# A change to a kernel

A Trainium2 kernel in raw Bass. Each change is traced through the code before it is run; then its result is given, and at the end why.

## The inputs

From the reference program:

~~~python
D_MODEL = 1024
BATCH = 1
SEQ = 256
DEPTH = 1
A_HEADS = 8
A_HEAD_DIM = 64
A_WIDTH = A_HEADS * A_HEAD_DIM
DILATED_PATTERNS = ((128, 1), (512, 4), (2048, 16))
BAND_BLOCK = 128
B_HEADS = 4
QK_NOPE_DIM = 128
QK_ROPE_DIM = 64
QK_HEAD_DIM = QK_NOPE_DIM + QK_ROPE_DIM
V_HEAD_DIM = 128
Q_LORA_RANK = 256
KV_LORA_RANK = 256
B_WIDTH = B_HEADS * V_HEAD_DIM
ROPE_THETA = 10000.0
Q_BLOCK = 128
MIX_WIDTH = A_WIDTH + B_WIDTH
IN_PROJ_WIDTH = 3 * A_WIDTH + Q_LORA_RANK + KV_LORA_RANK + QK_ROPE_DIM
NUM_BUCKETS = 32
MAX_DISTANCE = 2048
N_EXPERTS = 32
TOP_K = 4
D_FF = D_MODEL
SWIGLU_LIMIT = 7.0
SWIGLU_ALPHA = 1.702
EXPERT_BLOCK = 256
RMS_EPS = 1e-6
kernel_name = 'hybrid_dilated_mla_moe_block'
_drawn_inputs = setup_inputs
def setup_inputs(seed: int = 0) -> dict:
    key = jax.random.key(seed)
    ks = jax.random.split(key, 20)
    f32 = jnp.float32
    def nrm(k, shape, scale):
        return jax.random.normal(k, shape, f32) * scale
    def gain(k, shape):
        return 1.0 + 0.02 * jax.random.normal(k, shape, f32)
    L = DEPTH
    return {
        'x': nrm(ks[0], (BATCH, SEQ, D_MODEL), 1.0),
        'attn_norm_g': gain(ks[1], (L, D_MODEL)),
        'w_in': nrm(ks[2], (L, D_MODEL, IN_PROJ_WIDTH), D_MODEL ** -0.5),
        'a_q_norm_g': gain(ks[3], (L, A_HEAD_DIM)),
        'a_k_norm_g': gain(ks[4], (L, A_HEAD_DIM)),
        'rel_bias': nrm(ks[5], (NUM_BUCKETS, A_HEADS), 0.5),
        'q_a_norm_g': gain(ks[6], (L, Q_LORA_RANK)),
        'w_q_b': nrm(ks[7], (L, Q_LORA_RANK, B_HEADS * QK_HEAD_DIM), Q_LORA_RANK ** -0.5),
        'kv_a_norm_g': gain(ks[8], (L, KV_LORA_RANK)),
        'w_kv_b': nrm(ks[9], (L, KV_LORA_RANK, B_HEADS * (QK_NOPE_DIM + V_HEAD_DIM)), KV_LORA_RANK ** -0.5),
        'b_q_norm_g': gain(ks[10], (L, QK_HEAD_DIM)),
        'b_k_norm_g': gain(ks[11], (L, QK_HEAD_DIM)),
        'w_out': nrm(ks[12], (L, MIX_WIDTH, D_MODEL), MIX_WIDTH ** -0.5),
        'ffn_norm_g': gain(ks[13], (L, D_MODEL)),
        'router_w': nrm(ks[14], (L, D_MODEL, N_EXPERTS), D_MODEL ** -0.5),
        'router_b': nrm(ks[15], (L, N_EXPERTS), 0.01),
        'w_gate_up': nrm(ks[16], (L, N_EXPERTS, D_MODEL, 2 * D_FF), D_MODEL ** -0.5),
        'b_gate_up': nrm(ks[17], (L, N_EXPERTS, 2 * D_FF), 0.02),
        'w_down': nrm(ks[18], (L, N_EXPERTS, D_FF, D_MODEL), D_FF ** -0.5),
        'b_down': nrm(ks[19], (L, N_EXPERTS, D_MODEL), 0.02),
    }
def setup_inputs(seed=0):
    import zlib
    import numpy as np
    out = dict(_drawn_inputs(seed))
    spreads = {}
    factors = {'attn_norm_g': 3.108,
     'a_q_norm_g': 2.935,
     'a_k_norm_g': 6.662,
     'q_a_norm_g': 4.427,
     'b_q_norm_g': 3.984,
     'b_k_norm_g': 4.424,
     'b_gate_up': 5.194,
     'b_down': 21.341,
     'kv_a_norm_g': 3.209,
     'ffn_norm_g': 2.863,
     'router_b': 10.185}
    for name, (base, spread) in spreads.items():
        noise = np.random.default_rng([zlib.crc32(name.encode()), seed]).standard_normal(out[name].shape)
        drawn = base * np.exp(spread * noise) if base else spread * noise
        out[name] = jnp.asarray(drawn.astype(out[name].dtype))
    for name, factor in factors.items():
        out[name] = (out[name] * factor).astype(out[name].dtype)
    return out
~~~

## The kernel

This version passes the check below. Parts that the changes do not touch are left out, as marked.

~~~python
from contextlib import ExitStack
import numpy as np
import concourse.bass as bass
from concourse import mybir
F32 = mybir.dt.float32
BF16 = mybir.dt.bfloat16
I32 = mybir.dt.int32
ALU = mybir.AluOpType
ACT = mybir.ActivationFunctionType
AX = mybir.AxisListType.X
P = 128
SEQ, D = 256, 1024
TT = SEQ // P
KD = D // P
HALF = 512
# ... lines 16 to 22 left out
EXPERTS, TOP_K, FF = 32, 4, 1024
LIMIT, ALPHA = 7.0, 1.702
EPS = 1e-6
BUCKETS, MAX_DIST = 32, 2048
NEG = -1e30
LOW = -3e38
SLOT = 64
MAX_MORE = 16
MORE = MAX_MORE + 2
SLOTS = EXPERTS + MORE
GAIN_DMAS = 9
# ... lines 34 to 40 stand in the diff
    causal = np.concatenate([np.zeros((P, P)), np.where(k <= q, 0.0, NEG)], 1).astype(np.float32)
    inv = (np.float32(10000.0) ** (-np.arange(0, ROPE, 2, dtype=np.float32) / np.float32(ROPE))).astype(np.float32)
# ... lines 43 to 56 left out
    onehot = (bucket[None, :] == np.arange(BUCKETS)[:, None]).astype(np.float32)
# ... lines 58 to 61 left out
class Steps:
    def __init__(self, sem, names):
        self.sem, self.names, self.next = sem, list(names), 0
        assert len(set(self.names)) == len(self.names)
    def at(self, name):
        return self.names.index(name) + 1
    def done(self, name, instruction):
        assert self.names[self.next] == name, (self.names[self.next], name)
        self.next += 1
        instruction.then_inc(self.sem, 1)
def layer_kernel(nc, x, attn_norm_g, w_in, a_q_norm_g, a_k_norm_g, rel_bias, q_a_norm_g, w_q_b, kv_a_norm_g,
                 w_kv_b, b_q_norm_g, b_k_norm_g, w_out, ffn_norm_g, router_w, router_b, w_gate_up, b_gate_up,
                 w_down, b_down, c_all, c_rel, out):
    with ExitStack() as ctx:
        def sb(name, shape, dt=F32):
            return ctx.enter_context(nc.sbuf_tensor(name, shape, dt))
# ... lines 78 to 81 left out
        GU = [ring[:, b * KD * 2 * FF:(b + 1) * KD * 2 * FF].rearrange("p (k n) -> p k n", k=KD) for b in range(2)]
        DN = dring[:, :].rearrange("p (k n) -> p k n", k=KD)
        xs = sb("xs", [P, TT, D])
        hn = sb("hn", [P, TT, D])
        mt = sb("mt", [P, 7168])
# ... lines 87 to 93 left out
        gk_rope = sb("gk_rope", [P, ROPE])
        router_bias = sb("router_bias", [P, EXPERTS])
# ... lines 96 to 102 stand in the diff
        rs1 = short[:, 768:1024].rearrange("p (h r) -> p h r", h=B_HEADS)
# ... lines 104 to 107 left out
        turns = sb("turns", [1, 2], I32)
# ... lines 109 to 112 left out
        ident = cut(ca, c0, P); c0 += P
        iota = cut(ca, c0, 64); c0 += 64
        before = cut(ca, c0, P); c0 += P
        ones = cut(ca, c0, P); c0 += P
# ... lines 117 to 180 left out
        n_m1 = scut(TT)
        gain_a, gain_b = scut(1), scut(1)
        cnt, extra, cum = scut(1), scut(1), scut(1)
# ... lines 184 to 189 left out
        pos = rcut(TT * EXPERTS).rearrange("p (t e) -> p t e", t=TT)
        gate = rcut(TT * EXPERTS).rearrange("p (t e) -> p t e", t=TT)
        slot_first = rcut(SLOTS)
        rel_pos = [rcut(TT) for _ in range(2)]
        slot_gate = [rcut(TT) for _ in range(2)]
        R = sqw
        lg = R[:, 0:80].rearrange("p (t e) -> p t e", t=TT)
        rep = R[:, 80:160].rearrange("p (t e) -> p t e", t=TT)
        m8 = R[:, 160:176].rearrange("p (t e) -> p t e", t=TT)
        top4 = R[:, 176:192].rearrange("p (t e) -> p t e", t=TT)
        mask = R[:, 192:256].rearrange("p (t e) -> p t e", t=TT)
        ex = R[:, 256:320].rearrange("p (t e) -> p t e", t=TT)
        table_in = R[0:EXPERTS, 320:320 + 3 * MORE]
        tdist = R[0:EXPERTS, 400:400 + MORE]
        tlow = R[0:EXPERTS, 440:440 + MORE]
        table = R[:, 480:480 + 3 * MORE]
        pairs = R[:, 560:561]
        PAIR = 2 * SLOT
# ... lines 208 to 218 stand in the diff
        y_banks = bank[4:8]
        y_acc = [y_banks[0:2], y_banks[2:4]]
        jobs = [("gA", "dve", "gA")]
# ... lines 222 to 238 left out
        jobs += [("vA0", "dve", "vA0"), ("vB0", "dve", "vB0")]
# ... lines 240 to 255 stand in the diff
                     + ["pK0", "pK1"]
# ... lines 257 to 259 left out
                     + [f"{n}{t}" for t in range(2) for n in ("tnk", "trq", "trk", "tak")]
# ... lines 261 to 268 stand in the diff
                    + [f"{n}{t}" for t in range(2) for n in ("tnq", "taq")]
# ... lines 270 to 289 stand in the diff
        st_out = sem("st_out")
        gu_loaded = [[sem(f"gu_loaded{b}{c}") for c in range(NCHUNK)] for b in range(2)]
        dn_loaded = [sem(f"dn_loaded{c}") for c in range(DCHUNK)]
        gu_used, dn_used = sem("gu_used"), sem("dn_used")
        select_steps, sel_ready, onehot_ready = sem("select_steps"), sem("sel_ready"), sem("onehot_ready")
        xet_done, xet_ready = sem("xet_done"), sem("xet_ready")
# ... lines 296 to 299 left out
        y_ready, y_final, out_ready = sem("y_ready"), sem("y_final"), sem("out_ready")
# ... lines 301 to 306 left out
        def dn_dram(e, c):
            rows = FF // DCHUNK
# ... lines 309 to 314 left out
        def _(sp):
# ... lines 316 to 320 left out
            for k in range(0, KD, KD // 2):
                sp.dma_start(w_c[:, k:k + KD // 2], w_rows[:, k:k + KD // 2, C_COL:C_COL + 512]).then_inc(ld[f"wC{2 * k // KD}"], 16)
            sp.dma_start(w_kpe, w_rows[:, :, KPE_COL:KPE_COL + ROPE]).then_inc(ld["wE"], 16)
            for k in range(0, KD, KD // 2):
                sp.dma_start(w_k[:, k:k + KD // 2], w_rows[:, k:k + KD // 2, 512:1024]).then_inc(ld[f"wK{2 * k // KD}"], 16)
            sp.dma_start(ca[:, P:], c_all[:, P:]).then_inc(ld["const"], 16)
            sp.dma_start(wqb, w_q_b[0].rearrange("(k p) n -> p k n", p=P)).then_inc(ld["lora"], 16)
# ... lines 328 to 333 stand in the diff
            sp.wait_ge(st_bias, 16)
            sp.dma_start(bias_a, bass.AP(dram_bias, P - 1, [[384 - 1, P], [P * 384, A_HEADS], [1, SEQ]])).then_inc(ld["bias_a"], 16)
            sp.dma_start(w_out_sb[1], w_out_rows[:, :, HALF:D]).then_inc(ld["wout1"], 16)
            for g, done in enumerate(("pE1", "pK1", "pQ1")):
                sp.wait_ge(pe_steps, PE.at(done))
                for c in chunks_of(g):
                    sp.dma_start(fill(GU[0], c), gu_dram(0, c)).then_inc(gu_loaded[0][c], 16)
# ... lines 341 to 391 left out
        def _(pe):
            def begin(name):
                n = job_at[name]
                if n >= 8:
                    _, engine, step = jobs[n - 8]
                    if engine == "dve":
                        pe.wait_ge(dve_steps, DVE.at(step))
                    else:
                        pe.wait_ge(act_steps, ACTS.at(step))
                return bank[n % 8]
# ... lines 402 to 514 left out
            for t in range(TT):
                pe.wait_ge(dve_steps, DVE.at(f"vB{t}"))
                for g in range(2):
                    turn(f"mT{t}{g}", [mixed[:, t, (4 * g + j) * P:(4 * g + j + 1) * P] for j in range(4)])
            def out_project(t, g):
# ... lines 520 to 563 stand in the diff
                        last = nc.tensor.matmul(y_acc[t][h][:, :], GT[:, t * P:(t + 1) * P], y_sb[:, h, :],
                                                start=False, stop=stop, skip_group_check=True)
                        if stop:
                            last.then_inc(y_final, 1)
# ... lines 568 to 626 stand in the diff
                            o = k * P + c * SLOT
                            for h in range(2):
# ... lines 629 to 634 stand in the diff
        @block.scalar
        def _(act):
            def own(name):
                act.wait_ge(act_steps, ACTS.at(name))
# ... lines 639 to 710 left out
            for g in range(0, 6, 2):
                copied(f"P1{g}", probT1[g], bank[job_at[f"P1{g}"] % 8][:, :])
# ... lines 713 to 734 stand in the diff
                ACTS.done(f"sq2_{t}{g}", nc.scalar.activation(hn[:, t, half], xs[:, t, half], ACT.Square, scale=float(D) ** -0.5,
                                                              accum_out=ss_2[:, t, g:g + 1]))
            def normalise(t):
                own(f"sq2_{t}1")
# ... lines 739 to 758 stand in the diff
                    nc.scalar.activation(s_sb, g_sb, ACT.Sigmoid, scale=ALPHA).then_inc(sig_ready, 1)
                    act.wait_ge(t_done, n + 1)
                    nc.scalar.activation(hT, ps_gate[:, :], ACT.Copy).then_inc(hT_ready, 1)
                    if b == 0:
                        act.wait_ge(gt_done, i + 1)
                        nc.scalar.activation(GT, ps_b[:, 0:SEQ], ACT.Copy).then_inc(gt_ready, 1)
                    act.wait_ge(dn_used, (n + 1) * DCHUNK)
# ... lines 766 to 771 stand in the diff
            def own(name):
                dve.wait_ge(dve_steps, DVE.at(name))
            def ps(name, rows=P):
                dve.wait_ge(pe_steps, PE.at(name))
                return bank[job_at[name] % 8][0:rows, :]
            def mean(name, r, add, times):
                DVE.done(name, V.tensor_scalar(r, r, add, times, ALU.add, ALU.mult))
            def with_gain(name, o, at, n=4):
                src = ps(name)[:, 0:512].rearrange("p (k t) -> p k t", k=4)
# ... lines 781 to 831 left out
            for t in range(TT):
                nk = (t + 1) * P
                for name, (tt, heads) in heads_of.items():
# ... lines 835 to 837 left out
                    for j, h in enumerate(heads):
                        r = r_a[:, t, h:h + 1] if h < 8 else r_q[:, t, h - 8:h - 7]
                        add = bias_a[:, h, SEQ - nk:SEQ] if h < 8 else causal[:, SEQ - nk:SEQ]
# ... lines 841 to 862 left out
            def residual(t, g):
                part = xs[:, t, g * HALF:(g + 1) * HALF]
                DVE.done(f"oP{t}{g}", V.tensor_tensor(part, ps(f"oP{t}{g}"), part, ALU.add))
            def mean2(t):
                dve.wait_ge(act_steps, ACTS.at(f"sq2_{t}1"))
                DVE.done(f"r2{t}", V.tensor_scalar(r_2[:, t:t + 1], ss_2[:, t, 0:1], ss_2[:, t, 1:2], EPS, ALU.add, ALU.add))
            def h2(t, g):
                with_gain(f"hT{t}{g}", h2T[:, 4 * g:4 * g + 4, t * P:(t + 1) * P], 8 + 4 * g)
            def logits(t):
                src = ps(f"lg{t}")
                dve.wait_ge(pool_steps, POOL.at(f"p2{t}"))
                DVE.done(f"lg{t}", V.scalar_tensor_tensor(lg[:, t, 0:EXPERTS], src[:, 0:EXPERTS], r_2[:, t:t + 1], router_bias[:, :],
                                                          ALU.mult, ALU.add))
            def choose(t):
                own(f"lg{t}")
                DVE.done(f"max8_{t}", V.max(m8[:, t, :], lg[:, t, 0:EXPERTS]))
                own(f"max8_{t}")
                DVE.done(f"top{t}", V.tensor_copy(top4[:, t, 0:TOP_K], m8[:, t, 0:TOP_K]))
                DVE.done(f"nm1_{t}", V.tensor_scalar(n_m1[:, t:t + 1], m8[:, t, 0:1], -1.0, None, ALU.mult))
                own(f"top{t}")
                DVE.done(f"rep{t}", V.match_replace(rep[:, t, 0:36], top4[:, t, :], lg[:, t, 0:36], -LOW))
# ... lines 884 to 929 stand in the diff
            DVE.done("x2", V.scalar_tensor_tensor(extra[0:E], cnt[0:E], 2.0 * SLOT, extra[0:E], ALU.is_gt, ALU.add))
            own("x2")
            DVE.done("x3", V.scalar_tensor_tensor(extra[0:E], cnt[0:E], 3.0 * SLOT, extra[0:E], ALU.is_gt, ALU.add))
            for t in range(TT):
                dve.wait_ge(act_steps, ACTS.at(f"exp{t}"))
# ... lines 935 to 938 left out
                DVE.done(f"grd{t}", V.reciprocal(g_den[:, t:t + 1], g_den[:, t:t + 1]))
# ... lines 940 to 948 stand in the diff
            own("tlt")
            DVE.done("tA", V.tensor_tensor(table_in[:, 0:MORE], table_in[:, 0:MORE], tlow, ALU.mult))
            own("tA")
            DVE.done("tR", V.scalar_tensor_tensor(table_in[:, MORE:2 * MORE], tdist, 1.0, table_in[:, 0:MORE], ALU.add, ALU.mult))
            DVE.done("tE", V.tensor_scalar(table_in[:, 2 * MORE:3 * MORE], table_in[:, 0:MORE], row_id[0:E], None, ALU.mult))
            for t in range(TT):
# ... lines 955 to 971 stand in the diff
            DVE.done("turns_less", V.tensor_scalar(turns[0:1, 1:2], pairs[0:1], float(EXPERTS // 2 - 1), None, ALU.add))
            DVE.done("turns", V.tensor_scalar(turns[0:1, 0:1], pairs[0:1], float(EXPERTS // 2), None, ALU.add))
# ... lines 974 to 977 left out
            DVE.done("first", V.scalar_tensor_tensor(slot_first[:, EXPERTS:SLOTS], table[:, MORE:2 * MORE], float(SLOT), slot_first[:, EXPERTS:SLOTS], ALU.mult, ALU.add))
# ... lines 979 to 993 stand in the diff
                    V.tensor_scalar(g_sb, ps_gate[:, :], LIMIT, None, ALU.min).then_inc(gate_ready, 1)
                    V.tensor_scalar(u_sb, ps_up[:, :], LIMIT, -LIMIT, ALU.min, ALU.max).then_inc(up_ready, 1)
                    dve.wait_ge(gate_ready, n + 1)
                    dve.wait_ge(up_ready, n + 1)
                    V.scalar_tensor_tensor(u_sb, u_sb, 1.0, g_sb, ALU.add, ALU.mult).then_inc(upgate_ready, 1)
                    dve.wait_ge(upgate_ready, n + 1)
                    dve.wait_ge(sig_ready, n + 1)
                    V.tensor_tensor(g_sb.rearrange("p (c q) -> p c q", c=4), s_sb.rearrange("p (q c) -> p c q", c=4),
                                    u_sb.rearrange("p (q c) -> p c q", c=4), ALU.mult).then_inc(h_ready, 1)
                    if b == 0:
                        dve.wait_ge(select_steps, (i + 1) * SEL_OPS)
# ... lines 1005 to 1012 stand in the diff
                    V.tensor_tensor(y_out[:, t, h * HALF:(h + 1) * HALF], y_acc[t][h][:, :], xs[:, t, h * HALF:(h + 1) * HALF],
                                    ALU.add).then_inc(out_ready, 1)
        @block.gpsimd
        def _(pool):
            G = nc.gpsimd
            def own(name):
                pool.wait_ge(pool_steps, POOL.at(name))
# ... lines 1020 to 1054 left out
                root(f"pk{t}", r_k[:, t, :], 4, f"rk{t}")
                root(f"pa{t}", r_a[:, t, :], 16, f"rAk{t}")
# ... lines 1057 to 1067 stand in the diff
                first = slot_first[:, bass.ds(n, 1)]
# ... lines 1069 to 1084 stand in the diff
    import numpy as _np
# ... lines 1086 to 1102 left out
~~~

## The check

Each version is built for the chip and then run in the instruction-level simulator with its race detector on. The run must end, and the outputs must be finite and agree with the reference within bounds. A version can fail by a data race, a semaphore race, a deadlock, NaN or inf, wrong values, a read of memory that it has not written, or a refusal by the build. The simulator fills memory that was never written with NaN and refuses most reads of bytes that still belong to an earlier tile. The race detector takes semaphore waits and drains, with what follows from them, as order. Queue order serves between TensorE's matmuls and transposes, except in the row-tile case below; on another engine it does not order a compute instruction's write after an earlier compute instruction's read, whatever the distance. It also counts as data races, when nothing orders them, two engines on one PSUM bank and 32-partition quadrant, reads included; two matmuls from different row tiles of one tiling mode into one bank and quadrant; and two Pool instructions in which different Q7 cores both read or both write the same 16 partitions, the cores being counted from each operand's start partition. A wait on an engine's compute instruction covers its earlier compute instructions. Most reads of SBUF or PSUM bytes last written under another tensor's name are refused, padding included.

## Change 1, to the kernel above

~~~diff
--- before.py
+++ after.py
@@ -34,7 +34,7 @@
 NCHUNK, DCHUNK = 4, 2
 def constants():
     eye = np.eye(P, dtype=np.float32)
-    iota = np.tile(np.arange(64, dtype=np.float32), (P, 1))
+    iota = np.tile(np.arange(1, 65, dtype=np.float32), (P, 1))
     before = np.triu(np.ones((P, P), np.float32), 1)
     ones = np.ones((P, P), np.float32)
     q, k = np.arange(P)[:, None], np.arange(P)[None, :]
@@ -96,7 +96,7 @@
         sqw = sb("sqw", [P, 1280])
         k_rot = sb("k_rot", [P, TT, ROPE])
         ffn_gain_pk = sb("ffn_gain_pk", [P, KD])
-        onehot = sb("onehot", [P, 2, SLOT], BF16)
+        onehot = sb("onehot", [P, 2, SLOT])
         short = sb("short", [P, KD * ROPE + 2 * B_HEADS * ROPE])
         w_kpe = short[:, 0:512].rearrange("p (k n) -> p k n", k=KD)
         rs0 = short[:, 512:768].rearrange("p (h r) -> p h r", h=B_HEADS)
@@ -208,11 +208,10 @@
         xeT = mt[:, 0:1024].rearrange("p (k j) -> p k j", k=KD)
         g_sb, u_sb, s_sb = mt[:, 1024:1536], mt[:, 1536:2048], mt[:, 2048:2560]
         hT = mt[:, 2560:3072]
-        sel = mt[:, 3072:3328].rearrange("p (t j) -> p t j", t=TT)
-        selG = mt[:, 3328:3584].rearrange("p (t j) -> p t j", t=TT)
-        GT = mt[:, 3584:3840]
-        bias_rest = mt[0:3 * EXPERTS, 4096:6144]
-        b_gu = mt[:, 6144:7168].bitcast(BF16)
+        sel = mt[:, 4096:4352].rearrange("p (t j) -> p t j", t=TT)
+        selG = mt[:, 4352:4608].rearrange("p (t j) -> p t j", t=TT)
+        GT = mt[:, 4608:4864]
+        b_gu = mt[:, 6656:7168]
         y_out = xs
         bank = [ctx.enter_context(nc.psum_tensor(f"bank{i}", [P, HALF], F32)) for i in range(8)]
         ps_gate, ps_up, ps_a, ps_b = bank[0:4]
@@ -240,16 +239,13 @@
         jobs += [(f"P1{g}", "dve" if g % 2 else "act", f"P1{g}") for g in range(6)]
         jobs += [("vA1", "dve", "vA1"), ("vB1", "dve", "vB1")]
         jobs += [(f"mT{t}{g}", "act", f"mT{t}{g}") for t in range(2) for g in range(2)]
-        jobs += [(f"oP{t}{g}", "dve", f"oP{t}{g}") for t, g in ((0, 0), (1, 0), (0, 1))]
-        jobs += [(f"hT{t}{g}", "dve", f"hT{t}{g}") for t, g in ((0, 0), (1, 0), (0, 1))]
-        jobs += [("oP11", "dve", "oP11"), ("lg0", "dve", "lg0"), ("hT11", "dve", "hT11"), ("lg1", "dve", "lg1")]
-        jobs += [("rank0", "dve", "posr0"), ("rank1", "dve", "posr1"), ("cnt", "dve", "cnt")]
-        jobs += [("y_zero2", "", ""), ("y_zero3", "", "")]
+        tail = ("oP00", "oP01", "hT00", "oP10", "hT01", "oP11", "lg0", "hT10", "rank0", "gather_a", "gather_b", "lg1", "hT11", "rank1")
+        jobs += [(n, "dve", n if n[:4] != "rank" else f"posr{n[4]}") for n in tail]
+        tail_done = ("oP00", "oP01", "hT00", "oP10", "hT01", "lg0", "hT10", "rank0", "oP11", "hT11", "lg1", "rank1")
         job_at = {n: i for i, (n, _, _) in enumerate(jobs)}
-        assert bank[job_at["y_zero2"] % 8] is y_banks[2]
-        cum_bank, gate_bank, table_bank = bank[0], bank[1], bank[0]
+        assert bank[job_at["gather_a"] % 8] is ps_a and bank[job_at["gather_b"] % 8] is ps_b
         pe_steps, dve_steps, act_steps, pool_steps = sem("pe_steps"), sem("dve_steps"), sem("act_steps"), sem("pool_steps")
-        PE = Steps(pe_steps, [n for n, _, _ in jobs if n not in ("y_zero2", "y_zero3")] + ["cum", "table", "gateT"])
+        PE = Steps(pe_steps, [n for n, _, _ in jobs[:-len(tail)]] + list(tail_done) + ["cnt", "cum", "gateT", "table"])
         ACTS = Steps(act_steps,
                      ["sqx0", "sqx1"]
                      + [f"{n}{t}" for t in range(2) for n in ("pC", "pE", "sqc", "sqc_b", "sqe")]
@@ -261,8 +257,7 @@
                      + [f"e{t}{h}" for t in range(2) for h in range(12)] + ["pV1"]
                      + [f"P1{g}" for g in range(0, 6, 2)]
                      + [f"mT{t}{g}" for t in range(2) for g in range(2)]
-                     + ["bias_hi", "bias_mid1", "bias_mid2", "bias_low"]
-                     + ["sq2_00", "sq2_10", "sq2_01", "hn0", "sq2_11", "hn1", "exp0", "exp1"])
+                     + ["sq2_00", "sq2_01", "hn0", "sq2_10", "exp0", "sq2_11", "hn1", "exp1"])
         DVE = Steps(dve_steps,
                     ["gA", "xT00", "xT01", "xT10", "xT11", "rx0", "rx1", "rc0", "rc1", "gB", "ga", "gb", "cT0", "cT1", "rel"]
                     + [f"{n}{t}" for t in range(2) for n in ("sumq", "rq", "sumk", "addk", "rk", "sumA", "rAq", "rAk", "nscale", "kpe", "kscale")]
@@ -270,20 +265,21 @@
                     + [x for n, (t, hs) in heads_of.items() if t == 0 for x in [f"{n}{h}" for h in hs]] + ["max0"]
                     + [x for n, (t, hs) in heads_of.items() if t == 1 for x in [f"{n}{h}" for h in hs]] + ["max1"]
                     + ["rden0", "P00", "P01", "P02", "vA0", "vB0", "rden1", "P11", "P13", "P15", "vA1", "vB1"]
-                    + ["bias_rest1", "bias_rest2"]
-                    + ["oP00", "oP10", "oP01", "r20", "hT00", "hT10", "hT01", "oP11", "r21", "low", "low4", "first0", "lg0", "hT11"]
-                    + [f"{n}0" for n in ("max8_", "top", "nm1_", "rep", "mask")] + ["lg1"]
+                    + ["low", "low4", "first0"]
+                    + ["oP00", "oP01", "hT00", "r20", "oP10", "hT01", "lg0"]
+                    + [f"{n}0" for n in ("max8_", "top", "nm1_", "rep", "mask")]
+                    + ["hT10", "posr0", "sel00", "oP11", "hT11", "r21", "lg1"]
                     + [f"{n}1" for n in ("max8_", "top", "nm1_", "rep", "mask")]
-                    + ["posr0", "pos0", "posr1", "pos1", "sel00", "sel01", "cnt", "x1", "x2", "x3"]
+                    + ["posr1", "sel01", "cnt", "x1", "x2", "x3"]
                     + [f"{n}{t}" for t in range(2) for n in ("gm", "gden", "grd", "gate")]
-                    + ["cum", "td", "tge", "tlt", "tA", "tR", "tE", "selG0", "selG1"] + [f"y_zero{n}" for n in range(4)]
+                    + ["cum", "td", "tge", "tlt", "tA", "tR", "tE"] + [f"y_zero{n}" for n in range(4)]
                     + ["table", "pairsum", "turns_less", "turns",
                        "slots_e", "main_e", "first_m", "first"])
         POOL = Steps(pool_steps,
                      ["half", "px0", "px1", "pc0", "pc1"]
                      + [f"{n}{t}" for t in range(2) for n in ("gk", "kc", "ks1", "ks2", "kadd")]
                      + [f"{n}{t}" for t in range(2) for n in ("gq", "qc", "qs1", "qs2", "qadd", "pq", "pk", "pa")]
-                     + ["zero_y", "p20", "p21", "zero_G"])
+                     + ["zero_y", "zero_G", "p20", "p21"])
         ld = {n: sem("ld_" + n) for n in ("x0", "x1", "g_attn", "gains", "ident", "const", "wC0", "wC1", "wE", "wK0", "wK1", "wQ", "wV", "lora", "rel", "small", "wout0", "wout1",
                                           "bias_a", "b_gu", "b_dn", "gain_pk")}
         st_bias = sem("st_bias")
@@ -328,6 +324,8 @@
             sp.dma_start(wkvb, w_kv_b[0].rearrange("(k p) n -> p k n", p=P)).then_inc(ld["lora"], 16)
             sp.dma_start(w_q, w_rows[:, :, 0:512]).then_inc(ld["wQ"], 16)
             sp.dma_start(w_v, w_rows[:, :, 1024:1536]).then_inc(ld["wV"], 16)
+            for j in range(4):
+                sp.dma_start(b_gu[j * EXPERTS:(j + 1) * EXPERTS, :], b_gate_up[0][:, j * HALF:(j + 1) * HALF]).then_inc(ld["b_gu"], 16)
             sp.wait_ge(dve_steps, DVE.at("rel"))
             sp.dma_start(dram_bias[:, :, :], rel_rev.unsqueeze(1).to_broadcast([A_HEADS, P, 384])).then_inc(st_bias, 16)
             sp.dma_start(w_out_sb[0], w_out_rows[:, :, 0:HALF]).then_inc(ld["wout0"], 16)
@@ -520,44 +518,59 @@
                 pe.wait_ge(ld[f"wout{g}"], 16)
                 pe.wait_ge(act_steps, ACTS.at(f"mT{t}1"))
                 b = begin(f"oP{t}{g}")
-                for k in range(KD):
+                PE.done(f"oP{t}{g}", out_part(b, t, g, range(KD)))
+            def out_part(b, t, g, ks):
+                for k in ks:
                     last = nc.tensor.matmul(b[:, :], mixT[:, k, t * P:(t + 1) * P], w_out_sb[g][:, k, :], start=k == 0, stop=k == KD - 1)
-                PE.done(f"oP{t}{g}", last)
+                return last
             def turn_x(t, g):
                 pe.wait_ge(dve_steps, DVE.at(f"oP{t}{g}"))
                 turn(f"hT{t}{g}", [xs[:, t, (4 * g + j) * P:(4 * g + j + 1) * P] for j in range(4)])
-            def logits(t):
-                b = begin(f"lg{t}")
-                for k in range(KD):
+            def logits(t, ks, b):
+                for k in ks:
                     if k % 4 == 0:
                         pe.wait_ge(dve_steps, DVE.at(f"hT{t}{k // 4}"))
                     last = nc.tensor.matmul(b[:, 0:EXPERTS], h2T[:, k, t * P:(t + 1) * P], w_router[:, k, :], start=k == 0, stop=k == KD - 1)
-                PE.done(f"lg{t}", last)
-            for t, g in ((0, 0), (1, 0), (0, 1)):
-                out_project(t, g)
-            for t, g in ((0, 0), (1, 0), (0, 1)):
-                turn_x(t, g)
-            out_project(1, 1)
+                return last
+            out_project(0, 0)
+            out_project(0, 1)
+            turn_x(0, 0)
+            out_project(1, 0)
+            turn_x(0, 1)
+            b_last = begin("oP11")
+            out_part(b_last, 1, 1, range(0, 4))
             pe.wait_ge(ld["small"], 32)
-            logits(0)
-            turn_x(1, 1)
-            logits(1)
+            b = begin("lg0")
+            PE.done("lg0", logits(0, range(KD), b))
+            turn_x(1, 0)
+            out_part(b_last, 1, 1, range(4, 6))
             b = begin("rank0")
             pe.wait_ge(dve_steps, DVE.at("mask0"))
             PE.done("rank0", nc.tensor.matmul(b[:, 0:EXPERTS], before, mask[:, 0, :], start=True, stop=True))
+            PE.done("oP11", out_part(b_last, 1, 1, range(6, KD)))
+            b_lg1 = begin("lg1")
+            logits(1, range(0, 4), b_lg1)
+            turn_x(1, 1)
+            def gather(blocks=range(KD), tiles=range(TT)):
+                for k in blocks:
+                    o = (ps_a if k < KD // 2 else ps_b)[:, (k % 4) * PAIR:(k % 4 + 1) * PAIR]
+                    for t in tiles:
+                        last = nc.tensor.matmul(o, hn[:, t, k * P:(k + 1) * P], sel[:, t, :], start=t == 0, stop=t == TT - 1,
+                                                skip_group_check=len(tiles) < TT)
+                return last
+            pe.wait_ge(dve_steps, DVE.at("sel00"))
+            pe.wait_ge(act_steps, ACTS.at("hn0"))
+            gather(range(0, 4), (0,))
+            PE.done("lg1", logits(1, range(4, KD), b_lg1))
+            gather(range(4, KD), (0,))
             b = begin("rank1")
             nc.tensor.matmul(b[:, 0:EXPERTS], ones, mask[:, 0, :], start=True, stop=False)
             pe.wait_ge(dve_steps, DVE.at("mask1"))
             PE.done("rank1", nc.tensor.matmul(b[:, 0:EXPERTS], before, mask[:, 1, :], start=False, stop=True))
-            b = begin("cnt")
-            nc.tensor.matmul(b[0:EXPERTS, 0:1], mask[:, 0, :], ones[:, 0:1], start=True, stop=False)
-            PE.done("cnt", nc.tensor.matmul(b[0:EXPERTS, 0:1], mask[:, 1, :], ones[:, 0:1], start=False, stop=True))
-            def gather(blocks=range(KD)):
-                for k in blocks:
-                    o = (ps_a if k < KD // 2 else ps_b)[:, (k % 4) * PAIR:(k % 4 + 1) * PAIR]
-                    for t in range(TT):
-                        last = nc.tensor.matmul(o, hn[:, t, k * P:(k + 1) * P], sel[:, t, :], start=t == 0, stop=t == TT - 1)
-                return last
+            pe.wait_ge(dve_steps, DVE.at("sel01"))
+            pe.wait_ge(act_steps, ACTS.at("hn1"))
+            gather(range(0, 4), (1,)).then_inc(xet_done, 1)
+            gather(range(4, KD), (1,)).then_inc(xet_done, 1)
             def scatter(stop):
                 for t in range(TT):
                     for h in range(2):
@@ -568,59 +581,66 @@
             def add_bias(b):
                 for u, ps in enumerate((ps_gate, ps_up)):
                     for h in range(2):
-                        nc.tensor.matmul(ps[64 * h:64 * h + 64, :], onehot[0:3 * EXPERTS, b, :],
-                                         b_gu[0:3 * EXPERTS, u * FF + h * HALF:u * FF + (h + 1) * HALF], start=False, stop=False)
-            pe.wait_ge(dve_steps, DVE.at("sel01"))
-            pe.wait_ge(act_steps, ACTS.at("hn1"))
-            gather(range(0, 2))
-            pe.wait_ge(dve_steps, DVE.at("x3"))
-            PE.done("cum", nc.tensor.matmul(cum_bank[0:EXPERTS, 0:1], before[0:EXPERTS, 0:EXPERTS], extra[0:EXPERTS, :], start=True, stop=True))
-            gather(range(2, 5))
-            pe.wait_ge(dve_steps, DVE.at("tE"))
-            PE.done("table", nc.tensor.matmul(table_bank[:, 0:3 * MORE], ones[0:EXPERTS, :], table_in, start=True, stop=True))
-            for t in range(TT):
-                last = nc.tensor.transpose(gate_bank[0:EXPERTS, t * P:(t + 1) * P], gate[:, t, :], ident)
-            PE.done("gateT", last)
-            gather(range(5, KD)).then_inc(xet_done, 1)
-            pe.wait_ge(dve_steps, DVE.at("turns"))
-            pe.wait_ge(ld["b_dn"], 16)
-            pe.wait_ge(act_steps, ACTS.at("bias_low"))
-            pe.wait_ge(y_ready, 1)
-            n_turns = pe.value_load(turns[0:1, 0:1], min_val=EXPERTS // 2, max_val=(EXPERTS + MAX_MORE) // 2)
-            with pe.Fori(0, n_turns) as i:
-                pe.wait_ge(xet_ready, i + 1)
+                        rows = slice((2 * u + h) * EXPERTS, (2 * u + h + 1) * EXPERTS)
+                        nc.tensor.matmul(ps[64 * h:64 * h + 64, :], onehot[rows, b, :], b_gu[rows, :], start=False, stop=False,
+                                         tile_position=(rows.start, 64 * h))
+            def gate_up(i, b, pieces, between=None):
+                for c in pieces:
+                    pe.wait_ge(gu_loaded[b][c], (i + 1) * 16)
+                    pe.wait_ge(xet_ready, i * 2 + (1 if c < NCHUNK // 2 else 2))
+                    for k in range(c * KD // NCHUNK, (c + 1) * KD // NCHUNK):
+                        for u, ps in enumerate((ps_gate, ps_up)):
+                            for h in range(2):
+                                last = nc.tensor.matmul(ps[64 * h:64 * h + 64, :], xeT[:, k, b * SLOT:(b + 1) * SLOT],
+                                                        GU[b][:, k, u * FF + h * HALF:u * FF + (h + 1) * HALF],
+                                                        start=k == 0, stop=k == KD - 1)
+                    last.then_inc(gu_used, 1)
+            def pair_of_experts(i, first):
                 for b in range(2):
                     n = i * 2 + b
-                    for c in range(NCHUNK):
-                        pe.wait_ge(gu_loaded[b][c], (i + 1) * 16)
-                        for k in range(c * KD // NCHUNK, (c + 1) * KD // NCHUNK):
-                            for u, ps in enumerate((ps_gate, ps_up)):
-                                for h in range(2):
-                                    last = nc.tensor.matmul(ps[64 * h:64 * h + 64, :], xeT[:, k, b * SLOT:(b + 1) * SLOT],
-                                                            GU[b][:, k, u * FF + h * HALF:u * FF + (h + 1) * HALF],
-                                                            start=k == 0, stop=k == KD - 1)
-                        last.then_inc(gu_used, 1)
-                        if c == NCHUNK // 2 - 1:
-                            pe.wait_ge(onehot_ready, n + 1)
-                            add_bias(b)
+                    gate_up(i, b, range(0, 1))
+                    if first and b == 0:
+                        pe.wait_ge(xet_ready, 2)
+                        nc.tensor.matmul(cnt_ps, mask[:, 0, :], ones[:, 0:1], start=True, stop=False)
+                        PE.done("cnt", nc.tensor.matmul(cnt_ps, mask[:, 1, :], ones[:, 0:1], start=False, stop=True))
+                    gate_up(i, b, range(1, 2))
+                    pe.wait_ge(onehot_ready, n + 1)
+                    add_bias(b)
+                    if first and b == 0:
+                        pe.wait_ge(dve_steps, DVE.at("x3"))
+                        PE.done("cum", nc.tensor.matmul(cum_ps, before[0:EXPERTS, 0:EXPERTS], extra[0:EXPERTS, :], start=True, stop=True))
+                    gate_up(i, b, range(2, 3))
+                    if first and b == 0:
+                        pe.wait_ge(dve_steps, DVE.at("gate1"))
+                        for t in range(TT):
+                            last = nc.tensor.transpose(gate_ps[:, t * P:(t + 1) * P], gate[:, t, :], ident)
+                        PE.done("gateT", last)
+                        pe.wait_ge(dve_steps, DVE.at("tE"))
+                        PE.done("table", nc.tensor.matmul(table_ps, ones[0:EXPERTS, :], table_in, start=True, stop=True))
+                    gate_up(i, b, range(3, 4))
                     if b == 0:
+                        if first:
+                            pe.wait_ge(dve_steps, DVE.at("table"))
+                            pe.wait_ge(ld["b_dn"], 16)
                         pe.wait_ge(y_ready, n + 1)
                         scatter(False)
+                        pe.wait_ge(sel_ready, i * 2 + 1)
                         for t in range(TT):
                             last = nc.tensor.transpose(ps_b[:, t * P:(t + 1) * P], selG[:, t, :], ident)
                         last.then_inc(gt_done, 1)
                     else:
                         pe.wait_ge(y_ready, n + 1)
                         pe.wait_ge(gt_ready, i + 1)
-                        pe.wait_ge(sel_ready, i + 1)
-                        gather().then_inc(xet_done, 1)
+                        pe.wait_ge(sel_ready, i * 2 + 2)
+                        gather(range(0, 4)).then_inc(xet_done, 1)
+                        gather(range(4, KD)).then_inc(xet_done, 1)
                     pe.wait_ge(h_ready, n + 1)
                     for c in range(4):
                         last = nc.tensor.transpose(ps_gate[:, c * P:(c + 1) * P], g_sb[:, c * P:(c + 1) * P], ident)
                     last.then_inc(t_done, 1)
                     pe.wait_ge(hT_ready, n + 1)
                     if b == 1:
-                        pe.wait_ge(xet_ready, i + 2)
+                        pe.wait_ge(xet_ready, i * 2 + 3)
                     for c in range(DCHUNK):
                         pe.wait_ge(dn_loaded[c], (n + 1) * 16)
                         for k in range(4):
@@ -629,6 +649,14 @@
                                 last = nc.tensor.matmul(ps_a[64 * h:64 * h + 64, :], hT[:, o:o + SLOT], DN[:, c * 4 + k, h * HALF:(h + 1) * HALF],
                                                         start=c == 0 and k == 0, stop=c == DCHUNK - 1 and k == 3)
                         last.then_inc(dn_used, 1)
+            cnt_ps, cum_ps, table_ps = ps_b[0:EXPERTS, 0:1], ps_b[0:EXPERTS, 8:9], ps_b[:, 64:64 + 3 * MORE]
+            gate_ps = ps_b[0:EXPERTS, 256:256 + SEQ]
+            pe.wait_ge(ld["b_gu"], 64)
+            pair_of_experts(0, True)
+            pe.wait_ge(dve_steps, DVE.at("turns"))
+            n_turns = pe.value_load(turns[0:1, 0:1], min_val=EXPERTS // 2, max_val=(EXPERTS + MAX_MORE) // 2)
+            with pe.Fori(1, n_turns) as i:
+                pair_of_experts(i, False)
             pe.wait_ge(y_ready, n_turns * 2 + 1)
             pe.wait_ge(gt_ready, n_turns)
             scatter(True)
@@ -713,22 +741,9 @@
             for t in range(TT):
                 for g in range(2):
                     copied(f"mT{t}{g}", mixT[:, 4 * g:4 * g + 4, t * P:(t + 1) * P], of(f"mT{t}{g}"))
-            act.wait_ge(pe_steps, PE.at("mT11"))
             act.wait_ge(pool_steps, POOL.at("zero_y"))
-            for q in range(3):
-                act.dma_start(bias_rest[q * EXPERTS:(q + 1) * EXPERTS, :], b_gate_up[0]).then_inc(ld["b_gu"], 16)
             act.dma_start(short[0:EXPERTS, :], b_down[0]).then_inc(ld["b_dn"], 16)
             act.dma_start(ffn_gain_pk[:, :], ffn_norm_g[0].rearrange("(p k) -> p k", k=KD)).then_inc(ld["gain_pk"], 16)
-            def bias_part(name, q0, q1):
-                rows = slice(q0 * EXPERTS, q1 * EXPERTS)
-                ACTS.done(name, nc.scalar.activation(b_gu[rows, :], bias_rest[rows, :], ACT.Copy))
-            act.wait_ge(ld["b_gu"], 48)
-            bias_part("bias_hi", 0, 3)
-            act.wait_ge(dve_steps, DVE.at("bias_rest1"))
-            bias_part("bias_mid1", 1, 2)
-            bias_part("bias_mid2", 2, 3)
-            act.wait_ge(dve_steps, DVE.at("bias_rest2"))
-            bias_part("bias_low", 2, 3)
             def square(t, g):
                 act.wait_ge(dve_steps, DVE.at(f"oP{t}{g}"))
                 half = slice(g * HALF, (g + 1) * HALF)
@@ -739,20 +754,21 @@
                 act.wait_ge(pool_steps, POOL.at(f"p2{t}"))
                 ACTS.done(f"hn{t}", nc.scalar.activation(hn[:, t, :].rearrange("p (k q) -> p k q", k=KD), xs[:, t, :].rearrange("p (q k) -> p k q", k=KD),
                                                          ACT.Copy, scale=r_2[:, t:t + 1]))
-            for t, g in ((0, 0), (1, 0), (0, 1)):
-                square(t, g)
+            def weights_of(t):
+                act.wait_ge(dve_steps, DVE.at(f"nm1_{t}"))
+                ACTS.done(f"exp{t}", nc.scalar.activation(ex[:, t, :], lg[:, t, 0:EXPERTS], ACT.Exp, bias=n_m1[:, t:t + 1]))
+            square(0, 0)
+            square(0, 1)
             normalise(0)
+            square(1, 0)
+            weights_of(0)
             square(1, 1)
             normalise(1)
-            for t in range(TT):
-                act.wait_ge(dve_steps, DVE.at(f"nm1_{t}"))
-                ACTS.done(f"exp{t}", nc.scalar.activation(ex[:, t, :], lg[:, t, 0:EXPERTS], ACT.Exp, bias=n_m1[:, t:t + 1]))
+            weights_of(1)
             act.wait_ge(pe_steps, PE.at("gateT"))
             act.wait_ge(pool_steps, POOL.at("zero_G"))
-            nc.scalar.activation(GT[0:EXPERTS, :], gate_bank[0:EXPERTS, 0:SEQ], ACT.Copy).then_inc(y_ready, 1)
-            act.wait_ge(dve_steps, DVE.at("turns"))
-            n_turns = act.value_load(turns[0:1, 0:1], min_val=EXPERTS // 2, max_val=(EXPERTS + MAX_MORE) // 2)
-            with act.Fori(0, n_turns) as i:
+            nc.scalar.activation(GT[0:EXPERTS, :], ps_b[0:EXPERTS, 256:256 + SEQ], ACT.Copy).then_inc(y_ready, 1)
+            def pair_of_experts(i):
                 for b in range(2):
                     n = i * 2 + b
                     act.wait_ge(gate_ready, n + 1)
@@ -766,6 +782,11 @@
                     for h in range(2):
                         last = nc.scalar.activation(y_sb[64 * b:64 * b + 64, h, :], ps_a[64 * h:64 * h + 64, :], ACT.Copy)
                     last.then_inc(y_ready, 1)
+            pair_of_experts(0)
+            act.wait_ge(dve_steps, DVE.at("turns"))
+            n_turns = act.value_load(turns[0:1, 0:1], min_val=EXPERTS // 2, max_val=(EXPERTS + MAX_MORE) // 2)
+            with act.Fori(1, n_turns) as i:
+                pair_of_experts(i)
         @block.vector
         def _(dve):
             V = nc.vector
@@ -884,46 +905,42 @@
                 own(f"rep{t}")
                 DVE.done(f"mask{t}", V.tensor_tensor(mask[:, t, :], rep[:, t, 0:EXPERTS], lg[:, t, 0:EXPERTS], ALU.not_equal))
             def take_tokens():
-                for k0, ps in ((0, ps_a), (4, ps_b)):
-                    last = V.tensor_tensor(xeT[:, k0:k0 + 4, :], ps[:, :].rearrange("p (k j) -> p k j", k=4),
-                                           ffn_gain_pk[:, k0:k0 + 4].unsqueeze(2).to_broadcast([P, 4, PAIR]), ALU.mult)
-                last.then_inc(xet_ready, 1)
-            def bias_minus(name, q0, q1):
-                rows = slice(q0 * EXPERTS, q1 * EXPERTS)
-                DVE.done(name, V.tensor_tensor(bias_rest[rows, :], bias_rest[rows, :], b_gu[rows, :], ALU.subtract))
-            dve.wait_ge(act_steps, ACTS.at("bias_hi"))
-            bias_minus("bias_rest1", 0, 3)
-            dve.wait_ge(act_steps, ACTS.at("bias_mid2"))
-            bias_minus("bias_rest2", 2, 3)
-            residual(0, 0)
-            residual(1, 0)
-            residual(0, 1)
-            mean2(0)
-            h2(0, 0)
-            h2(1, 0)
-            h2(0, 1)
-            residual(1, 1)
-            mean2(1)
+                for k0, ps, n in ((0, ps_a, 1), (4, ps_b, 2)):
+                    yield n
+                    V.tensor_tensor(xeT[:, k0:k0 + 4, :], ps[:, :].rearrange("p (k j) -> p k j", k=4),
+                                    ffn_gain_pk[:, k0:k0 + 4].unsqueeze(2).to_broadcast([P, 4, PAIR]), ALU.mult).then_inc(xet_ready, 1)
+            def place(t):
+                src = ps(f"rank{t}")
+                DVE.done(f"posr{t}", V.scalar_tensor_tensor(pos[:, t, :], src[:, 0:EXPERTS], 1.0, mask[:, t, :], ALU.add, ALU.mult))
+                own(f"posr{t}")
+                for b in range(2):
+                    last = V.tensor_scalar(sel[:, t, b * SLOT:(b + 1) * SLOT], iota, pos[:, t, b:b + 1], None, ALU.is_equal)
+                DVE.done(f"sel0{t}", last)
             DVE.done("low", V.memset(lg[:, :, EXPERTS:EXPERTS + 4], LOW))
             DVE.done("low4", V.memset(top4[:, :, TOP_K:8], LOW))
             DVE.done("first0", V.memset(slot_first[:, 0:EXPERTS], 0.0))
+            residual(0, 0)
+            residual(0, 1)
+            h2(0, 0)
+            mean2(0)
+            residual(1, 0)
+            h2(0, 1)
             logits(0)
+            choose(0)
+            h2(1, 0)
+            place(0)
+            residual(1, 1)
             h2(1, 1)
-            choose(0)
+            mean2(1)
             logits(1)
             choose(1)
-            for t in range(TT):
-                src = ps(f"rank{t}")
-                DVE.done(f"posr{t}", V.scalar_tensor_tensor(pos[:, t, :], src[:, 0:EXPERTS], 1.0, mask[:, t, :], ALU.add, ALU.mult))
-                own(f"posr{t}")
-                DVE.done(f"pos{t}", V.tensor_scalar(pos[:, t, :], pos[:, t, :], -1.0, None, ALU.add))
-            own("pos1")
-            for t in range(TT):
-                for b in range(2):
-                    last = V.tensor_scalar(sel[:, t, b * SLOT:(b + 1) * SLOT], iota, pos[:, t, b:b + 1], None, ALU.is_equal)
-                DVE.done(f"sel0{t}", last)
+            place(1)
+            dve.wait_ge(ld["gain_pk"], 16)
+            for n in take_tokens():
+                dve.wait_ge(xet_done, n)
             E = EXPERTS
-            DVE.done("cnt", V.tensor_copy(cnt[0:E], ps("cnt", E)[:, 0:1]))
+            dve.wait_ge(pe_steps, PE.at("cnt"))
+            DVE.done("cnt", V.tensor_copy(cnt[0:E], ps_b[0:E, 0:1]))
             own("cnt")
             DVE.done("x1", V.tensor_scalar(extra[0:E], cnt[0:E], float(SLOT), None, ALU.is_gt))
             own("x1")
@@ -940,9 +957,9 @@
                 own(f"grd{t}")
                 DVE.done(f"gate{t}", V.tensor_scalar(gate[:, t, :], ex[:, t, :], g_den[:, t:t + 1], None, ALU.mult))
             dve.wait_ge(pe_steps, PE.at("cum"))
-            DVE.done("cum", V.tensor_copy(cum[0:E], cum_bank[0:E, 0:1]))
+            DVE.done("cum", V.tensor_copy(cum[0:E], ps_b[0:E, 8:9]))
             own("cum")
-            DVE.done("td", V.tensor_scalar(tdist, iota[0:E, 0:MORE], cum[0:E], None, ALU.subtract))
+            DVE.done("td", V.tensor_scalar(tdist, iota[0:E, 0:MORE], cum[0:E], 1.0, ALU.subtract, ALU.subtract))
             own("td")
             DVE.done("tge", V.tensor_scalar(tlow, tdist, 0.0, None, ALU.is_ge))
             DVE.done("tlt", V.tensor_scalar(table_in[:, 0:MORE], tdist, extra[0:E], None, ALU.is_lt))
@@ -955,17 +972,11 @@
                 for b in range(2):
                     last = V.tensor_scalar(selG[:, t, b * SLOT:(b + 1) * SLOT], iota, pos[:, t, b:b + 1], gate[:, t, b:b + 1],
                                            ALU.is_equal, ALU.mult)
-                DVE.done(f"selG{t}", last)
+            last.then_inc(sel_ready, 1)
             for n in range(4):
-                if n >= 2:
-                    _, engine, step = jobs[job_at[f"y_zero{n}"] - 8]
-                    if engine == "act":
-                        dve.wait_ge(act_steps, ACTS.at(step))
-                    else:
-                        own(step)
                 DVE.done(f"y_zero{n}", V.memset(y_banks[n][:, :], 0.0))
             dve.wait_ge(pe_steps, PE.at("table"))
-            DVE.done("table", V.tensor_copy(table, table_bank[:, 0:3 * MORE]))
+            DVE.done("table", V.tensor_copy(table, ps_b[:, 64:64 + 3 * MORE]))
             own("table")
             DVE.done("pairsum", V.tensor_reduce(pairs[0:1], table[0:1, 0:MORE].rearrange("p (s two) -> p two s", two=2)[:, 0, :], AX, ALU.add))
             own("pairsum")
@@ -979,15 +990,14 @@
             def select():
                 for t in range(TT):
                     for b in range(2):
-                        V.tensor_scalar(sel[:, t, b * SLOT:(b + 1) * SLOT], iota, rel_pos[b][:, t:t + 1], None, ALU.is_equal)
+                        last = V.tensor_scalar(sel[:, t, b * SLOT:(b + 1) * SLOT], iota, rel_pos[b][:, t:t + 1], None, ALU.is_equal)
+                last.then_inc(sel_ready, 1)
+                for t in range(TT):
+                    for b in range(2):
                         last = V.tensor_scalar(selG[:, t, b * SLOT:(b + 1) * SLOT], iota, rel_pos[b][:, t:t + 1], slot_gate[b][:, t:t + 1],
                                                ALU.is_equal, ALU.mult)
                 last.then_inc(sel_ready, 1)
-            dve.wait_ge(xet_done, 1)
-            dve.wait_ge(ld["gain_pk"], 16)
-            take_tokens()
-            n_turns = dve.value_load(turns[0:1, 0:1], min_val=EXPERTS // 2, max_val=(EXPERTS + MAX_MORE) // 2)
-            with dve.Fori(0, n_turns) as i:
+            def pair_of_experts(i):
                 for b in range(2):
                     n = i * 2 + b
                     dve.wait_ge(gu_used, (n + 1) * NCHUNK)
@@ -1005,8 +1015,12 @@
                         dve.wait_ge(gt_done, i + 1)
                         select()
                     else:
-                        dve.wait_ge(xet_done, i + 2)
-                        take_tokens()
+                        for m in take_tokens():
+                            dve.wait_ge(xet_done, (i + 1) * 2 + m)
+            pair_of_experts(0)
+            n_turns = dve.value_load(turns[0:1, 0:1], min_val=EXPERTS // 2, max_val=(EXPERTS + MAX_MORE) // 2)
+            with dve.Fori(1, n_turns) as i:
+                pair_of_experts(i)
             for t in range(TT):
                 for h in range(2):
                     dve.wait_ge(y_final, 2 * t + h + 1)
@@ -1057,11 +1071,13 @@
             POOL.done("zero_y", G.memset(short[:, :], 0.0))
             for b in range(2):
                 G.tensor_copy(onehot[:, b, :], eye3[:, b:b + 1].to_broadcast([P, SLOT])).then_inc(onehot_ready, 1)
+            pool.wait_ge(pe_steps, PE.at("vB1"))
+            POOL.done("zero_G", G.memset(GT, 0.0))
             for t in range(TT):
                 root(f"p2{t}", r_2[:, t:t + 1], 1, f"r2{t}")
-            pool.wait_ge(pe_steps, PE.at("oP11"))
-            POOL.done("zero_G", G.memset(GT, 0.0))
             def slot_expert(n):
+                if isinstance(n, int):
+                    return n
                 return pool.value_load(slot_e[0:1, bass.ds(n, 1)], min_val=0, max_val=EXPERTS - 1)
             def select(b, n):
                 e = slot_expert(n)
@@ -1069,16 +1085,19 @@
                 G.tensor_tensor(rel_pos[b].unsqueeze(2), pos[:, :, bass.ds(e, 1)], first.unsqueeze(1).to_broadcast([P, TT, 1]),
                                 ALU.subtract).then_inc(select_steps, 1)
                 G.tensor_copy(slot_gate[b].unsqueeze(2), gate[:, :, bass.ds(e, 1)]).then_inc(select_steps, 1)
-            pool.wait_ge(dve_steps, DVE.at("first"))
-            n_turns = pool.value_load(turns[0:1, 0:1], min_val=EXPERTS // 2, max_val=(EXPERTS + MAX_MORE) // 2)
-            with pool.Fori(0, n_turns) as i:
-                pool.wait_ge(xet_done, i + 1)
+            def pair_of_experts(i):
                 for b in range(2):
                     select(b, i * 2 + (b + 2))
                 for b in range(2):
                     e = slot_expert(i * 2 + (b + 2))
                     pool.wait_ge(gu_used, i * (2 * NCHUNK) + (b + 1) * NCHUNK)
                     G.tensor_copy(onehot[:, b, :], eye3[:, bass.ds(e, 1)].to_broadcast([P, SLOT])).then_inc(onehot_ready, 1)
+            pool.wait_ge(dve_steps, DVE.at("first"))
+            pair_of_experts(0)
+            n_turns = pool.value_load(turns[0:1, 0:1], min_val=EXPERTS // 2, max_val=(EXPERTS + MAX_MORE) // 2)
+            with pool.Fori(1, n_turns) as i:
+                pool.wait_ge(sel_ready, i * 2 + 1)
+                pair_of_experts(i)
 _INS = ['x', 'attn_norm_g', 'w_in', 'a_q_norm_g', 'a_k_norm_g', 'rel_bias', 'q_a_norm_g', 'w_q_b', 'kv_a_norm_g', 'w_kv_b',
         'b_q_norm_g', 'b_k_norm_g', 'w_out', 'ffn_norm_g', 'router_w', 'router_b', 'w_gate_up', 'b_gate_up', 'w_down', 'b_down']
 def kernel(**inputs):
~~~

### Trace

1. Hunks in order.
- `iota` now runs 1..64; `pos` keeps its +1.
- `onehot` and `b_gu` become F32. `b_gu` is `mt[:, 6656:7168]`, loaded by four SP DMAs on `ld["b_gu"]`. `sel`, `selG`, `GT` move to `mt` columns 4096-4864. `bias_rest` goes.
- `jobs` gets a 14-name `tail`; `gather_a`/`gather_b` map to `ps_a`/`ps_b`. The step lists are reordered.
- PE: the tail is interleaved; the first `gather` is split by tile `t`; `add_bias` uses four row tiles; `cnt`, `cum`, `table`, `gateT` move into `ps_b`; pair 0 is peeled off the loop.
- ACT: the bias splitting and the `mT11` wait go; pair 0 is peeled.
- DVE: `take_tokens` increments `xet_ready` twice; `place(t)` is new; `sel_ready` counts twice a trip; `y_zero` loses its waits.
- Pool: `zero_G` follows PE `vB1`; pair 0 is peeled; the loop waits on `sel_ready`.

2. Banks of the tail. The assert puts `gather_a` (tail index 9) on bank 2, so the bank is (index+1) mod 8. oP00 1, oP01 2, hT00 3, oP10 4, hT01 5, oP11 6, lg0 7, hT10 0, rank0 1, gather 2 and 3, lg1 4, hT11 5, rank1 6. The old assert put `y_zero2`, index 13 of the old tail, on bank 6, which gives the same offset, so the new assert holds.

3. Are the reused banks free? `begin("lg1")` waits for DVE `oP10`, `hT11` for `hT01`, `rank1` for `oP11`, `rank0` for `oP00`. The gather never calls `begin`. Banks 2 and 3 were last read by DVE `oP01` and `hT00`, and both precede `sel00` in the DVE list; `pe.wait_ge(dve_steps, DVE.at("sel00"))` covers them. While `oP11` is open on bank 6 and `lg1` on bank 4, the interleaved matmuls write banks 7, 0, 1 and 5, 2, so no open group of these two is cleared.

4. Step orders and cycles. PE completes oP00, oP01, hT00, oP10, hT01, lg0, hT10, rank0, oP11, hT11, lg1, rank1, as `tail_done` lists; then cnt, cum, gateT, table in `pair_of_experts(0, True)`. DVE and ACT code follow their lists. `hn0` needs `p20`, which needs `r20`, which needs `sq2_01` after DVE `oP01`; none of these waits on a later PE step. `exp0` needs `nm1_0`, earlier than DVE `oP11`. `exp1` needs `nm1_1`, and `gate1` follows it. No cycle forms.

5. The split gather. The matmul has `start=t == 0, stop=t == TT - 1`, and block k writes columns `(k % 4) * 128` to `+128` of bank 2 or 3. The old order was k outer, t inner: each block's `start` was followed at once by its accumulate. The new order for bank 2 is `gather(range(0, 4), (0,))`, four matmuls with `start=True`, and much later `gather(range(0, 4), (1,))`, four with `start=False`. Does the t=1 matmul add to the t=0 result?
The Trainium skill, "PSUM — Partial Sum Buffer", states that a first matmul clears the written-bits of the whole 2 KiB bank on the quadrants it writes, and that a later matmul without the flag overwrites where the bit is clear, with no error.
Run on bank 2, all four quadrants: k=0 sets columns 0-127. k=1 clears them and sets 128-255. k=2 leaves only 256-383. k=3 leaves only 384-511. Then t=1: k=0, 1, 2 find clear bits and overwrite; k=3 adds. Bank 3 behaves the same for k=4..7.
So for k = 0, 1, 2, 4, 5, 6 the result is only `hn[:,1]ᵀ·sel[:,1]`. Slots filled by tokens 0..127 become 0 in six of eight feature blocks of `xeT`, for experts 0 and 1. `skip_group_check=len(tiles) < TT` is true on these calls, so the group check is off. About 128·4/32 = 16 tile-0 tokens per expert get a wrong, finite expert output. The loop's gathers keep both tiles and are unaffected.

6. `add_bias` row tiles. For `ps_gate`, h=0 uses rows 0-31 into partitions 0-63, and h=1 rows 32-63 into partitions 64-127. `ps_up` takes rows 64-95 and 96-127 likewise. Different row tiles share a bank but never a quadrant, so the detector's rule for one tiling mode is not met. The neighbouring `gate_up` matmuls use all 128 rows, another tiling. `tile_position=(rows.start, 64 * h)` matches the operands' start partitions. Both operands are F32. `onehot` rows 96-127 need `eye3` to repeat the identity four times; its definition is left out.

7. `b_gu`. Four DMAs give 64, and `pe.wait_ge(ld["b_gu"], 64)` waits for the full count. Chunk j = 2u+h holds columns `u*FF + h*HALF`, as before. The load has no wait before it; whether attention uses `mt[:, 6656:7168]` is in lines left out. The same holds for `sel` at 4096-4352 and `GT` at 4608-4864 zeroed after PE `vB1`.

8. `ps_b` in pair 0. `cnt` follows `xet_ready` ≥ 2, so the DVE read of bank 3 is done. `cum` follows `x3`, after the DVE `cnt` read. The `gateT` transposes wait only for `gate1`, while the DVE `cum` read comes after `gate1` in the DVE queue: PE writes columns 256-511 of bank 3, partitions 0-31, with nothing ordering them against `V.tensor_copy(cum[0:E], ps_b[0:E, 8:9])`. PE waits for `tE` only after the transposes. DVE waits for PE `cum`, not `gateT`. Same bank, same quadrant 0, two engines: this is unordered.

9. The next access to bank 3. ACT copies `ps_b[0:EXPERTS, 256:256 + SEQ]` after `PE.at("gateT")` and `zero_G` only. That read is unordered against the DVE `cum` read, against the PE `table` matmul into `ps_b[:, 64:64 + 3 * MORE]` (which waits only for `tE`), and against the DVE `table` copy. The check counts two engines on one bank and quadrant as a data race, reads included. The old code kept these apart with `gate_bank` on bank 1. Three pairs on bank 3, quadrant 0, have no semaphore chain on any schedule.

10. Loop counters. `xet_done` reaches 2 before the loop; DVE waits for (i+1)·2+m: 3, 4 at i=0, and 33, 34 at i=15. `xet_ready` waits are 2i+1, 2i+2, and 2i+3 before the down matmuls into `ps_a`. `sel_ready` is 1 after the first `selG`, then 2i+2 and 2i+3 in `select()`; PE waits for 2i+1 and 2i+2. Pool's wait for 2i+1 at i=1 is 3, after the DVE reads of `rel_pos` and `slot_gate`. Counts match.

11. Indices. Rank r gives `pos` r+1, matched by `iota` r+1 at slot r; unselected tokens give 0 and match nothing for a first slot offset of 0. `tdist` subtracts the extra 1. `y_zero` on banks 4-7 follows DVE `posr1`, `hT11`, `lg1` and `lg0`, the last readers.

12. Weighing. Step 5 gives wrong values for certain, but they are finite and are compared only when the run ends. Steps 8 and 9 give unordered accesses to bank 3, quadrant 0, met during pair 0, first the `gateT` transposes against the DVE `cum` read. The race detector should report these before outputs are compared. The forecast is a data race, with wrong values next.

Verdict before the run: it fails with a data race (chance of passing: 3 in 100).

### Result

The version failed with a data race.

~~~text
PsumBankConflict: PSUM bank conflict (core 0): DVE READ(bank3) and the earlier PE WRITE(bank3) both use PSUM bank 3, partitions 0-31, and nothing orders them: the earlier instruction is PE instruction #407 and engine DVE is only synchronized with PE instructions through #397.
Prior Instruction I-983 :  PE Matmult out=[dt.float32@bank3_set+384:[[512, 32], [1, 128]]] in=[dt.float32@ca_set:[[1025, 128], [1, 128]], dt.float32@rt_set+96:[[192, 128], [1, 32]]] start_tensor_calc=True stop_tensor_calc=True is_transpose=True tile_size=(128, 32) tile_position=(0, 0)  update:S[pe_steps]++1
Current Instruction I-1792 : DVE TensorCopy wait:S[pe_steps]>=79 out=[dt.float32@st_set+118:[[128, 32], [1, 1]]] in=[dt.float32@bank3_set+8:[[512, 32], [1, 1]]]  update:S[dve_steps]++1
~~~

## Trying a fix

Step 8 found it: I-983, PE instruction #407, is the second `gateT` transpose; I-1792 is the DVE `cum` read, synchronized through #397. Both use bank 3, partitions 0-31. The patch also mends step 9's ACT read and step 5's split gather.

~~~diff
--- before.py
+++ after.py
@@ -556,5 +556,6 @@
                     o = (ps_a if k < KD // 2 else ps_b)[:, (k % 4) * PAIR:(k % 4 + 1) * PAIR]
                     for t in tiles:
-                        last = nc.tensor.matmul(o, hn[:, t, k * P:(k + 1) * P], sel[:, t, :], start=t == 0, stop=t == TT - 1,
+                        last = nc.tensor.matmul(o, hn[:, t, k * P:(k + 1) * P], sel[:, t, :],
+                                                start=t == 0 and (k % 4 == 0 or len(tiles) == TT), stop=t == TT - 1,
                                                 skip_group_check=len(tiles) < TT)
                 return last
@@ -612,9 +613,10 @@
                     gate_up(i, b, range(2, 3))
                     if first and b == 0:
-                        pe.wait_ge(dve_steps, DVE.at("gate1"))
+                        pe.wait_ge(dve_steps, DVE.at("cum"))
                         for t in range(TT):
                             last = nc.tensor.transpose(gate_ps[:, t * P:(t + 1) * P], gate[:, t, :], ident)
                         PE.done("gateT", last)
                         pe.wait_ge(dve_steps, DVE.at("tE"))
+                        pe.wait_ge(y_ready, 1)
                         PE.done("table", nc.tensor.matmul(table_ps, ones[0:EXPERTS, :], table_in, start=True, stop=True))
                     gate_up(i, b, range(3, 4))
~~~

DVE `cum` follows `gate1`, so one wait covers both. `y_ready` at 1 puts the ACT copy before `table`; it needs only `gateT` and `zero_G`, so no cycle forms. In the split gather one start clears each bank, later blocks overwrite, and tile 1 adds. The unprinted definition of `eye3` and any unprinted use of the shifted `iota` could still give wrong values. A pass is likely. Chance of passing: 82 in 100.

The patched version passed the check.

The run confirms the patch's three edits together; none was tested alone, and the patched version was not run on a chip. The patch cures the fault. It gives up the overlap of the transposes with the `cum` read, and of `table` with the ACT copy. Moving the transposes behind the existing `tE` wait would serve the first pair too. "needs only `gateT` and `zero_G`" omits ACT's earlier queue, such as `exp1`, which `gate1` already follows.

## Why change 1 failed

The deciding rule comes from the check: two engines on one bank and quadrant need an order, whatever the columns. Before the change, `cum_bank` on `bank[0]` and `gate_bank` on `bank[1]` kept these accesses apart. On a chip the kernel's results would be harmed when the accesses overlap: the Trainium skill, "PSUM — Partial Sum Buffer", reports a collision error and wrong reads even at disjoint columns.

The trace in hindsight. Step 8 decided it and named the reported pair. The three ACT pairs of step 9 were not reported; the patched version orders them with its waits on `cum` and `y_ready`. Step 5's overwrite was never run by itself, since the race stopped the failing version first; the patched version keeps the split gather and clears each bank once. Steps 6 and 7 rested on left-out lines (`eye3`, attention's use of `mt`), and step 2 inferred the bank offset from the assert. The patched version keeps those lines, which settles these doubts for the check only.

To carry over. When a change packs several small PSUM results into one bank at different columns, list every engine's access to that bank and quadrant and find the semaphore waits or drains that order each pair from two different engines. Disjoint columns give no protection.
